# A change to a kernel

A Trainium2 kernel in raw Bass. Each change is traced through the code before it is run; then its result is given, and at the end why.

## The inputs

From the reference program:

~~~python
D_MODEL = 1024
BATCH = 1
SEQ = 1024
DEPTH = 2
A_HEADS = 8
A_HEAD_DIM = 64
A_WIDTH = A_HEADS * A_HEAD_DIM
IDX_HEADS = 8
IDX_DIM = 64
TOPK_MAX = 256
Q_BLOCK = 128
REL_BUCKETS = 32
REL_MAX_DIST = 128
B_HEADS = 4
B_KEY_DIM = 64
B_VAL_DIM = 128
B_KEY_WIDTH = B_HEADS * B_KEY_DIM
B_VAL_WIDTH = B_HEADS * B_VAL_DIM
GATE_RANK = 16
GATE_NORMALIZER = 16.0
GLA_CHUNK = 64
LRU_WIDTH = D_MODEL
LRU_BLOCKS = 4
LRU_BLOCK_DIM = LRU_WIDTH // LRU_BLOCKS
CONV_WIDTH = 4
LRU_C = 8.0
EPS = 1e-6
N_EVEN = (DEPTH + 1) // 2
N_ODD = DEPTH // 2
EVEN_SPLIT_SIZES = (
    A_WIDTH, A_WIDTH, A_WIDTH, A_WIDTH,
    IDX_HEADS * IDX_DIM, IDX_DIM, IDX_HEADS,
    B_KEY_WIDTH, B_KEY_WIDTH, B_VAL_WIDTH,
    B_VAL_WIDTH, GATE_RANK,
)
EVEN_IN = sum(EVEN_SPLIT_SIZES)
MIX_WIDTH_EVEN = A_WIDTH + B_VAL_WIDTH
kernel_name = "hybrid_dsa_gla_rglru_sandwich"
_drawn_inputs = setup_inputs
def setup_inputs(seed: int = 0) -> dict:
    key = jax.random.key(seed)
    ks = jax.random.split(key, 20)
    f32 = jnp.float32
    def nrm(k, shape, scale):
        return jax.random.normal(k, shape, f32) * scale
    u = jax.random.uniform(ks[16], (N_ODD, LRU_WIDTH), f32, 0.9, 0.999)
    a0 = u ** (1.0 / LRU_C)
    return {
        'x': nrm(ks[0], (BATCH, SEQ, D_MODEL), 1.0),
        'rel_bias': nrm(ks[1], (REL_BUCKETS, A_HEADS), 0.2),
        'pre_norm': 1.0 + nrm(ks[2], (DEPTH, D_MODEL), 0.05),
        'post_norm': 1.0 + nrm(ks[3], (DEPTH, D_MODEL), 0.05),
        'even_w_in': nrm(ks[4], (N_EVEN, D_MODEL, EVEN_IN), D_MODEL ** -0.5),
        'even_gate_w2': nrm(ks[5], (N_EVEN, GATE_RANK, B_KEY_WIDTH), GATE_RANK ** -0.5),
        'even_gate_b2': nrm(ks[6], (N_EVEN, B_KEY_WIDTH), 0.1),
        'even_w_out': nrm(ks[7], (N_EVEN, MIX_WIDTH_EVEN, D_MODEL), MIX_WIDTH_EVEN ** -0.5),
        'odd_w_in': nrm(ks[8], (N_ODD, D_MODEL, 2 * LRU_WIDTH), D_MODEL ** -0.5),
        'odd_conv_w': nrm(ks[9], (N_ODD, CONV_WIDTH, LRU_WIDTH), CONV_WIDTH ** -0.5),
        'odd_conv_b': nrm(ks[10], (N_ODD, LRU_WIDTH), 0.02),
        'odd_w_a': nrm(ks[11], (N_ODD, LRU_BLOCKS, LRU_BLOCK_DIM, LRU_BLOCK_DIM), LRU_BLOCK_DIM ** -0.5),
        'odd_b_a': nrm(ks[12], (N_ODD, LRU_WIDTH), 0.02),
        'odd_w_x': nrm(ks[13], (N_ODD, LRU_BLOCKS, LRU_BLOCK_DIM, LRU_BLOCK_DIM), LRU_BLOCK_DIM ** -0.5),
        'odd_b_x': nrm(ks[14], (N_ODD, LRU_WIDTH), 0.02),
        'odd_lambda': jnp.log(a0) - jnp.log1p(-a0),
        'odd_w_out': nrm(ks[15], (N_ODD, LRU_WIDTH, D_MODEL), LRU_WIDTH ** -0.5),
    }
def setup_inputs(seed=0):
    import zlib
    import numpy as np
    out = dict(_drawn_inputs(seed))
    spreads = {}
    factors = {'rel_bias': 3.087, 'odd_b_a': 22.387, 'odd_b_x': 8.0}
    for name, (base, spread) in spreads.items():
        noise = np.random.default_rng([zlib.crc32(name.encode()), seed]).standard_normal(out[name].shape)
        drawn = base * np.exp(spread * noise) if base else spread * noise
        out[name] = __import__('jax').numpy.asarray(drawn.astype(out[name].dtype))
    for name, factor in factors.items():
        out[name] = (out[name] * factor).astype(out[name].dtype)
    return out
~~~

## The kernel

This version passes the check below. Parts that the changes do not touch are left out, as marked.

~~~python
from contextlib import ExitStack, contextmanager
import numpy as np
import concourse.bass as bass
from concourse import mybir
F32 = mybir.dt.float32
F32R = mybir.dt.float32r
BF16 = mybir.dt.bfloat16
I32 = mybir.dt.int32
ALU = mybir.AluOpType
ACT = mybir.ActivationFunctionType
P = 128
T = 1024
D = 1024
NT = T // P
KD = D // P
HALF = 512
A_HEADS, A_DIM = 8, 64
PAIRS = A_HEADS // 2
TOPK = 256
B_HEADS, B_KEY, B_VAL = 4, 64, 128
# ... lines 21 to 37 left out
def pieces(w):
    return (1, w) if w <= HALF else (2, w // 2)
class Tally:
    def __init__(self, sem):
        self.sem, self.n = sem, 0
# ... lines 43 to 55 left out
def build(nc, x, rel_bias, pre_norm, post_norm, even_w_in, even_gate_w2, gate_b2, even_w_out,
          odd_w_in, odd_channels, odd_w_a, odd_w_x, odd_w_out, near_buckets, out):
    ctx = ExitStack()
    KB = 1024
    BASE = 16512
    R0, R1, R2, R3 = BASE, BASE + 64 * KB, BASE + 128 * KB, BASE + 168 * KB
    R4 = R3 + 39424
    def at(name, shape, dt, offset):
        return nc.alloc_sbuf_tensor_at(name, shape, dt, offset=offset)
    def dram(name, shape):
        return nc.dram_tensor(name, shape, F32).ap()
    def sem(name):
        return ctx.enter_context(nc.semaphore(name))
# ... lines 69 to 76 left out
    raw = at("raw", [P, 2, KD, P], F32, R2)
    raw_row = at("raw_row", [P, 2, D], F32, R2)
    wH = at("wH", [P, 4, KD, P], F32R, R2 + 8 * KB)
    wL = at("wL", [P, 4, KD, P], F32R, R2 + 24 * KB)
    xt0 = at("xt0", [P, 2, D], F32, R3)
    hn0 = at("hn0", [P, 2, D], F32, R3 + 8 * KB)
    wpre0 = at("wpre0", [P, D], F32, R3 + 16 * KB)
    junk0 = at("junk0", [P, D], BF16, R3 + 20 * KB)
    sqH = at("sqH", [P, 2, T], F32R, R3 + 22 * KB)
    sqL = at("sqL", [P, 2, T], F32R, R3 + 30 * KB)
    iqS = at("iqS", [P, A_HEADS, T], F32R, R1)
    ikH = at("ikH", [P, T], F32R, R1 + 32 * KB)
    ikL = at("ikL", [P, T], F32R, R1 + 36 * KB)
    rawm = at("rawm", [P, KD, P], F32, R1 + 40 * KB)
    mxH = at("mxH", [P, KD, P], F32R, R1 + 44 * KB)
    mxL = at("mxL", [P, KD, P], F32R, R1 + 48 * KB)
    relu = at("relu", [P, 2, T], F32, R1 + 52 * KB)
    iwblr = at("iwblr", [P, T], F32, R1 + 60 * KB)
    reltab = at("reltab", [BUCKETS, A_HEADS], F32, R1)
    nbt = at("nbt", [BUCKETS, 3 * P], F32, R1 + 1 * KB)
    brow = at("brow", [A_HEADS, 3 * P], F32, R1 + 3 * KB)
    w2 = at("w2", [P, 2, P], F32, R1 + 42 * KB)
    sc_off, o1 = {}, 0
    for qb in QBS:
        sc_off[qb] = o1
        o1 += (qb + 1) * P
    score = at("score", [P, o1], F32, R3)
    low_mask = at("low_mask", [P, 3 * P], F32, R3 + o1 * 4)
    nearm = at("nearm", [P, NT, NEAR], BF16, R3 + (o1 + 3 * P) * 4)
    score16 = at("score16", [P, o1], BF16, R3 + (o1 + 3 * P) * 4 + 4 * KB)
    v = at("v", [P, NT, A_HEADS * A_DIM], F32, R3 + (o1 + 3 * P) * 4 + 4 * KB)
    def score_of(qb):
        return score[:, sc_off[qb]:sc_off[qb] + (qb + 1) * P]
    def mask_of(qb):
        return score_of(qb) if qb in QBS else low_mask[:, qb * P:(2 * qb + 1) * P]
# ... lines 112 to 117 stand in the diff
    rej = at("rej", [P, 6], I32, SM + 32)
    cnt = at("cnt", [P, 6], F32, SM + 64)
    need = at("need", [P, 6], F32, SM + 96)
    bit_i = at("bit_i", [P, 32], I32, SM + 128)
    bit_f = at("bit_f", [P, 32], I32, SM + 256)
    ones_bf = at("ones_bf", [P, T], BF16, R2 + 20 * KB)
    eqt = at("eqt", [P, T], BF16, R2 + 22 * KB)
    rank = at("rank", [P, T], F32, R1 + 36 * KB)
    junk1 = at("junk1", [P, 3, T], BF16, R1 + 43 * KB)
    kdec = at("kdec", [P, 2, T], F32, R1 + 49 * KB)
    g_a = at("g_a", [P, T], F32, R1 + 36 * KB)
    g_b = at("g_b", [P, T], F32, R2 + 32 * KB)
    g_b1 = at("g_b1", [P, T], F32, R2 + 36 * KB)
    g_c = at("g_c", [P, T], F32, R2 + 20 * KB)
    kn = at("kn", [P, 2, 2, P], F32, R1 + 60 * KB)
    g_d = at("g_d", [P, T], F32, R1 + 32 * KB)
    gjunk = at("gjunk", [P, B_HEADS, B_VAL], BF16, R2 + 19 * KB)
    reset = at("reset", [P, T], BF16, R2 + 16 * KB)
    tri = at("tri", [P, P], I32, R2 + 18 * KB)
    tri_f = at("tri_f", [P, P], F32, R2 + 18 * KB + 512)
    att = at("att", [P, 2, B_HEADS, P], F32, R2 + 32 * KB)
    state = at("state", [P, 4, 2, B_VAL], F32, R2 + 36 * KB)
    g_st = at("g_st", [P, 2, B_HEADS * B_VAL], F32, R1 + 32 * KB)
    qS = at("qS", [P, 2, T], F32R, R1 + 16 * KB)
    kSH = at("kSH", [P, 2, T], F32R, R1 + 24 * KB)
    kSL = at("kSL", [P, 2, T], F32R, R1 + 32 * KB)
    prob = at("prob", [P, 2, T], F32, R1 + 40 * KB)
    pT = at("pT", [P, 2, HALF], F32, R1 + 48 * KB)
    near = at("near", [P, 2, NEAR], F32, R1 + 52 * KB)
    stH = at("stH", [P, 2, T], F32R, R2 + 16 * KB)
# ... lines 148 to 156 stand in the diff
    tmp1 = at("tmp1", [P, 2, D], F32, R3 + 8 * KB)
    hn1 = at("hn1", [P, 2, D], F32, R3 + 16 * KB)
    junk2 = at("junk2", [P, D], BF16, R3 + 24 * KB)
    wpre1 = at("wpre1", [P, D], F32, R3 + 26 * KB)
    wpost = at("wpost", [P, D], F32, R3 + 33280)
    h1H = at("h1H", [P, KD, T], F32R, R1 + 16 * KB)
    h1L = [at("h1L0", [P, KD // 2, T], F32R, R1), at("h1L1", [P, KD // 2, T], F32R, R1 + 48 * KB)]
    gw_raw = at("gw_raw", [P, 2, 2, 2 * P], F32, R3)
    gwH = at("gwH", [P, 2, 2, 2 * P], F32R, R3 + 4 * KB)
    gwL = at("gwL", [P, 2, 2, 2 * P], F32R, R3 + 8 * KB)
    t_r = at("t_r", [P, T], F32, R3 + 12 * KB)
    t_i = at("t_i", [P, T], F32, R3 + 16 * KB)
    t_a = at("t_a", [P, T], F32, R3 + 20 * KB)
    t_t = at("t_t", [P, T], F32, R3 + 24 * KB)
    silu_g = at("silu_g", [P, 2, T], F32, R0 + 56 * KB)
    xr = at("xr", [P, T + 4], F32, R3 + 28 * KB)
    w2oH = at("w2oH", [P, KD, D], F32R, R1)
    w2oL = at("w2oL", [P, KD, D], F32R, R1 + 32 * KB)
    ysH = at("ysH", [P, 2, KD, P], F32R, R2 + 16 * KB)
    ysL = at("ysL", [P, 2, KD, P], F32R, R2 + 32 * KB)
    xt2 = at("xt2", [P, 2, D], F32, R3)
    tmp2 = at("tmp2", [P, 2, D], F32, R3 + 8 * KB)
    junk3 = at("junk3", [P, D], BF16, R3 + 16 * KB)
# ... lines 180 to 192 left out
    ps = ctx.enter_context(nc.psum_tensor("ps", [P, 8, HALF], F32))
    bias_d = dram("bias_d", [A_HEADS, P, 3 * P])
    gate_d = dram("gate_d", [KD, P, T])
    gla_d = dram("gla_d", [T, B_HEADS * B_VAL])
# ... lines 197 to 201 left out
    C_BQK, C_BV, C_AG, C_BG, C_AV, C_PAIR, C_WOE, C_ODD, C_WOO = 4, 8, 12, 16, 20, 24, 32, 40, 56
    def dst_slot(c):
        return c % 2 if C_AV <= c < C_WOE else c % 4
    Q_IQ, Q_MIX, Q_IW, Q_BQK, Q_BV, Q_AG, Q_BG, Q_GATE, Q_AV, Q_PAIR = 0, 8, 10, 11, 19, 35, 43, 51, 55, 71
    def used_up(c):
# ... lines 207 to 210 left out
        if c < C_AG:
            return Q_BV + NT * ((c - C_BV) // 2 + 1)
        if c < C_AV:
            return Q_AG + 2 * (c - C_AG) + 2
        return Q_AV + NT * ((c - C_AV) // 2 + 1)
# ... lines 216 to 222 left out
    proj_full, proj_high, proj_free = sem("proj_full"), sem("proj_high"), sem("proj_free")
    bias_sum, bias_row, bias_out = sem("bias_sum"), sem("bias_row"), sem("bias_out")
    iq_stacked = [sem("iq_stacked0"), sem("iq_stacked1")]
    ik_stacked = sem("ik_stacked")
    sc_full, relu_done, acc_done, diag_done, upper_done = (sem(n) for n in ("sc_full", "relu_done", "acc_done", "diag_done", "upper_done"))
    mask_ready, mask_low, near_base = sem("mask_ready"), sem("mask_low"), sem("near_base")
    gate_out = [sem("gate_out0"), sem("gate_out1")]
    w2_in = sem("w2_in")
    gla_const, ln_ready, cum_ready, exp_ready, decs_ready = (sem(n) for n in ("gla_const", "ln_ready", "cum_ready", "exp_ready", "decs_ready"))
    kn_full, kn_ready, att_full, att_ready, u_full, st_ready, o_full, o_out, gla_norm, gla_scaled = (
        sem(n) for n in ("kn_full", "kn_ready", "att_full", "att_ready", "u_full", "st_ready", "o_full", "o_out", "gla_norm", "gla_scaled"))
    gla_root, upper_used = sem("gla_root"), sem("upper_used")
    gla_out = [sem("gla_out0"), sem("gla_out1")]
    stacked = [sem("stacked0"), sem("stacked1")]
    near_in = [sem("near_in0"), sem("near_in1")]
# ... lines 238 to 244 stand in the diff
    rms1_ready, h1_ready, h1_turned, h1h_done, h1l_done = (sem(n) for n in ("rms1_ready", "h1_ready", "h1_turned", "h1h_done", "h1l_done"))
    par_in, lam_1, lam_3 = sem("par_in"), sem("lam_1"), sem("lam_3")
    gw_in, gw_hi, gw_lo, gw_used = sem("gw_in"), sem("gw_hi"), sem("gw_lo"), sem("gw_used")
    xr_ready, conv_done, xch_done, xcl_done = sem("xr_ready"), sem("conv_done"), sem("xch_done"), sem("xcl_done")
    odd_full, xr_pad, sgg_done, silu_g_done = sem("odd_full"), sem("xr_pad"), sem("sgg_done"), sem("silu_g_done")
    gate_full, gate_sig, decay_done, tanh_done, ratio_done, mult_done, y_done = (
        sem(n) for n in ("gate_full", "gate_sig", "decay_done", "tanh_done", "ratio_done", "mult_done", "y_done"))
    x2_in, o2_out = [sem("x2_in0"), sem("x2_in1")], [sem("o2_out0"), sem("o2_out1")]
    ys_hi, ys_lo, mix2_full, post2_rms, post2_done, x2_ready = (sem(n) for n in ("ys_hi", "ys_lo", "mix2_full", "post2_rms", "post2_done", "x2_ready"))
    dve_step, act_step, pool_step, pe_step = sem("dve_step"), sem("act_step"), sem("pool_step"), sem("pe_step")
    S_BANK = [2, 4]
# ... lines 256 to 267 left out
    def _(sp):
        def load_raw(c):
            if c >= 2:
                sp.wait_ge(w_lo, c - 1)
            starts = {0: IQ, C_BQK: BQ, C_BV: BV, C_AG: AG, C_BG: BG, C_AV: AV}
# ... lines 273 to 303 left out
        for c in range(4):
            load_raw(c + 2)
            sp.wait_ge(proj_free, 2 * c + 2)
            for e in range(2):
                lo, hi = slice(0, 64), slice(64, P)
                src = slice(64 * e, 64 * e + 64)
                sp.dma_start(iqS[lo, 2 * c + e, :].bitcast(F32), sqH[src, c % 2, :].bitcast(F32)).then_inc(iq_stacked[c % 2], 16)
                sp.dma_start(iqS[hi, 2 * c + e, :].bitcast(F32), sqL[src, c % 2, :].bitcast(F32)).then_inc(iq_stacked[c % 2], 16)
        sp.wait_ge(proj_free, Q_IW)
        sp.dma_start(ikH[64:P, :].bitcast(F32), ikH[0:64, :].bitcast(F32)).then_inc(ik_stacked, 16)
        sp.dma_start(ikL[64:P, :].bitcast(F32), ikL[0:64, :].bitcast(F32)).then_inc(ik_stacked, 16)
        sp.wait_ge(mixed_lo, 1)
        sp.dma_start(w2[IW_BLR_AT:IW_BLR_AT + RANK, :, :], even_gate_w2[0].rearrange("r (a c) -> r a c", a=2)).then_inc(w2_in, 16)
        for c in range(6, C_AG + 3):
# ... lines 318 to 324 stand in the diff
        load_raw(C_AV + 2)
        load_raw(C_AV + 3)
        load_raw(C_PAIR)
        load_raw(C_PAIR + 1)
        for t in range(NT):
            sp.wait_ge(gla_scaled, t + 1)
            sp.dma_start(gla_d[t * P:(t + 1) * P, :], g_st[:, t % 2, :]).then_inc(gla_out[t % 2], 16)
        sp.dma_start(odd_par, odd_channels).then_inc(par_in, 16)
        for p in range(PAIRS):
            load_raw(C_PAIR + 2 * p + 2)
            load_raw(C_PAIR + 2 * p + 3)
            if p == 0:
# ... lines 337 to 340 left out
            sp.wait_ge(proj_free, Q_PAIR + 4 * p + 4)
            for e in range(2):
                if p:
                    sp.wait_ge(s_full, NU * (p - 1) + NT * (e + 1))
                src = slice(64 * e, 64 * e + 64)
                for dst, half in ((qS[0:64, e, :], stH[src, 0, :]), (qS[64:P, e, :], stL[src, 0, :]),
                                  (kSH[0:64, e, :], stH[src, 1, :]), (kSH[64:P, e, :], stH[src, 1, :]),
                                  (kSL[0:64, e, :], stL[src, 1, :]), (kSL[64:P, e, :], stL[src, 1, :])):
                    sp.dma_start(dst.bitcast(F32), half.bitcast(F32)).then_inc(stacked[e], 16)
                if p:
                    sp.wait_ge(near_ready, NU * (p - 1) + NT * (e + 1))
                sp.dma_start(near[:, e, :], bass.AP(tensor=bias_d.tensor, offset=(2 * p + e) * P * 3 * P + P - 1,
                                                    ap=[[3 * P - 1, P], [1, NEAR]])).then_inc(near_in[e], 16)
        for k in range(2, KD):
# ... lines 355 to 376 stand in the diff
                sp.wait_ge(x1_ready, u + 1)
                sp.dma_start(x1_d[u * P:(u + 1) * P, :], xt1[:, u % 2, :]).then_inc(x1_out[u % 2], 16)
        for e in range(2):
            sp.wait_ge(x1_out[e], 16 * NT // 2)
        sp.wait_ge(h1_ready, NT)
        def load_gates(n):
            for g, w in enumerate((odd_w_a, odd_w_x)):
                sp.dma_start(gw_raw[:, g, :, :], w[0, n].rearrange("(k p) e -> p k e", p=P)).then_inc(gw_in, 16)
        load_gates(0)
        for n in range(LRU_BLOCKS):
            for j in range(4):
                c = C_ODD + 4 * n + j + 2
# ... lines 389 to 406 left out
    def _(pool):
        def low(c):
            pool.wait_ge(w_hi, c + 1)
            if C_WOE <= c < C_ODD or c >= C_WOO:
                k = c - (C_WOE if c < C_ODD else C_WOO)
                hi, lo = (woH, woL) if c < C_ODD else (w2oH, w2oL)
                pool.tensor_tensor(lo[:, k, :], raw_row[:, c % 2, :], hi[:, k, :].bitcast(F32), ALU.subtract).then_inc(w_lo, 1)
            else:
                s = dst_slot(c)
                pool.tensor_tensor(wL[:, s, :, :], raw[:, c % 2, :, :], wH[:, s, :, :].bitcast(F32), ALU.subtract).then_inc(w_lo, 1)
# ... lines 417 to 424 left out
        for c in range(4):
            low(c)
        pool.wait_ge(mixed_hi, 1)
        pool.tensor_tensor(mxL[:, :, :], rawm[:, :, :], mxH[:, :, :].bitcast(F32), ALU.subtract).then_inc(mixed_lo, 1)
        low(4)
        low(5)
# ... lines 431 to 433 left out
            pool.affine_select(out=diag, in_=diag, compare_op=ALU.is_ge, fill=NEG, base=0,
                               pattern=[[-1, P]], channel_multiplier=1).then_inc(diag_done, 1)
            pool.wait_ge(diag_done, n + 1)
            pool.tensor_copy(score16[:, sc_off[qb]:sc_off[qb] + (qb + 1) * P],
                             score_of(qb).bitcast(BF16)[:, 1:2 * (qb + 1) * P:2]).then_inc(upper_done, 1)
            if n == 0:
                pool.memset(low_mask[:, :], 0.0).then_inc(pool_step, 1)
                pool.wait_ge(pool_step, 2)
                for b in range(2):
                    pool.affine_select(out=mask_of(b), in_=mask_of(b), compare_op=ALU.is_ge, fill=NEG, base=b * P,
                                       pattern=[[-1, (b + 1) * P]], channel_multiplier=1).then_inc(mask_low, 1)
        pool.iota(bit_f[:, 0:BITS], pattern=[[-1, BITS]], base=127 + BITS - 1, channel_multiplier=0).then_inc(mask_low, 1)
# ... lines 446 to 453 stand in the diff
        pool.wait_ge(pool_step, 4)
        pool.memset(reset[:, 0:T:CHUNK], 0.0).then_inc(gla_const, 1)
        pool.affine_select(out=tri_f[:, :], in_=tri_f[:, :], compare_op=ALU.is_gt, fill=1.0, base=0,
                           pattern=[[-1, P]], channel_multiplier=1).then_inc(pool_step, 1)
        pool.wait_ge(pool_step, 5)
        pool.memset(tri_f[0:64, 64:P], 0.0).then_inc(pool_step, 1)
        pool.wait_ge(pool_step, 6)
        pool.tensor_copy(tri[:, :], tri_f[:, :]).then_inc(gla_const, 1)
        for c in range(C_AV, C_PAIR):
            low(c)
        pool.wait_ge(decs_ready, 2)
        pool.memset(att[:, :, :, :], 0.0).then_inc(gla_const, 1)
        pool.memset(state[:, 0, :, :], 0.0).then_inc(gla_const, 1)
        pool.memset(ones_bf[:, :], 1.0).then_inc(gla_const, 1)
        low(C_PAIR)
        low(C_PAIR + 1)
        for t in range(NT + 1):
# ... lines 471 to 474 left out
            if t:
                u = t - 1
                pool.wait_ge(gla_norm, u + 1)
                gn = g_st[:, u % 2, :].rearrange("p (h n) -> p h n", h=B_HEADS)
                rs = grstd[:, u * B_HEADS:(u + 1) * B_HEADS].unsqueeze(2).to_broadcast([P, B_HEADS, B_VAL])
                pool.tensor_tensor(gn, gn, rs, ALU.mult).then_inc(gla_scaled, 1)
# ... lines 481 to 489 left out
            pool.wait_ge(s_masked, NU * p + u + 1)
            dst = mask_of(qb)[:, (qb + 1) * P - w:]
            pool.tensor_tensor(dst, nearm[:, qb, NEAR - w:NEAR], near[:, e, NEAR - w:NEAR], ALU.add).then_inc(near_ready, 1)
        with rounds(pool, PAIRS - 1) as p:
            for u in range(NU):
                near_bias(p, u)
                if u == 0:
                    low_pair(C_PAIR + 2 * p + 2, 0)
                if u == 4:
                    low_pair(C_PAIR + 2 * p + 3, 1)
        for u in range(NU):
# ... lines 501 to 509 stand in the diff
            pool.wait_ge(ms_hi, t + 1)
            if t >= 2:
                pool.wait_ge(mix_full, t - 1)
            pool.tensor_tensor(msL[:, t % 2, :, :], mixT[:, :, t * P:(t + 1) * P], msH[:, t % 2, :, :].bitcast(F32),
                               ALU.subtract).then_inc(ms_lo, 1)
        def low_odd(c, s):
            pool.wait_ge(w_hi, c + 1)
            pool.tensor_tensor(wL[:, s, :, :], raw[:, s % 2, :, :], wH[:, s, :, :].bitcast(F32), ALU.subtract).then_inc(w_lo, 1)
        def low_gates(n):
            pool.wait_ge(gw_hi, n + 1)
            pool.tensor_tensor(gwL[:, :, :, :], gw_raw[:, :, :, :], gwH[:, :, :, :].bitcast(F32), ALU.subtract).then_inc(gw_lo, 1)
# ... lines 521 to 530 left out
        for k in range(KD):
            low(C_WOO + k)
# ... lines 533 to 539 left out
    def _(act):
        def high(c):
            act.wait_ge(raw_in[c % 2], 16 * (c // 2 + 1))
            if C_WOE <= c < C_ODD or c >= C_WOO:
                k = c - (C_WOE if c < C_ODD else C_WOO)
                if c < C_ODD:
                    act.wait_ge(proj_full, Q_PAIR + 4 * PAIRS)
                else:
                    act.wait_ge(odd_full, 5 + 8 * LRU_BLOCKS)
                act.activation((woH if c < C_ODD else w2oH)[:, k, :], raw_row[:, c % 2, :], ACT.Copy).then_inc(w_hi, 1)
                return
            if 4 <= c < C_PAIR + 2:
                act.wait_ge(proj_full, used_up(c - (4 if c < C_AV + 2 else 2)))
            act.activation(wH[:, dst_slot(c), :, :], raw[:, c % 2, :, :], ACT.Copy).then_inc(w_hi, 1)
# ... lines 554 to 570 left out
        for t in range(NT):
# ... lines 572 to 575 left out
            act.activation(hH[:, :, t * P:(t + 1) * P], ps[:, b:b + 2, :].rearrange("p b (k n) -> p (b k) n", n=P),
                           ACT.Copy).then_inc(hh_done, 1)
# ... lines 578 to 581 left out
            if t == 5:
                act.wait_ge(bias_sum, 1)
                act.activation(brow[:, :], ps[0:A_HEADS, 7, 0:3 * P], ACT.Copy).then_inc(bias_row, 1)
        for c in range(4):
            if c + 2 < 4:
                high(c + 2)
            elif c == 2:
                act.wait_ge(mixed_in, 32)
                act.wait_ge(mixed_pad, 2)
                act.activation(mxH[:, :, :], rawm[:, :, :], ACT.Copy).then_inc(mixed_hi, 1)
# ... lines 592 to 595 left out
            for hf in range(2):
                act.wait_ge(proj_full, 2 * c + hf + 1)
                act.activation(sqH[:, c % 2, hf * HALF:(hf + 1) * HALF], ps[:, hf, :], ACT.Copy).then_inc(proj_high, 1)
        high(5)
        for hf in range(2):
            cols = slice(hf * HALF, (hf + 1) * HALF)
            act.wait_ge(proj_full, Q_MIX + hf + 1)
            act.activation(iwblr[0:A_HEADS, cols], ps[64:64 + A_HEADS, hf, :], ACT.Copy)
            act.activation(iwblr[IW_BLR_AT:IW_BLR_AT + RANK, cols], ps[IW_BLR_AT:IW_BLR_AT + RANK, hf, :], ACT.Copy)
            act.activation(ikH[0:64, cols], ps[0:64, hf, :], ACT.Copy).then_inc(proj_high, 1)
# ... lines 606 to 616 left out
        for c in range(C_BQK, C_BV):
            high(c + 2)
            for hf in range(2):
                q = Q_BQK + 2 * (c - C_BQK) + hf
                act.wait_ge(proj_full, q + 1)
                act.activation(bqk[:, c - C_BQK, hf * HALF:(hf + 1) * HALF], ps[:, q % 2, :], ACT.Copy).then_inc(proj_free, 1)
        for s in range(2):
            high(C_BV + 2 * s + 2)
            high(C_BV + 2 * s + 3)
            for t in range(NT):
                q = Q_BV + NT * s + t
                act.wait_ge(proj_full, q + 1)
                act.activation(bv[:, t, s * NEAR:(s + 1) * NEAR], ps[:, q % 2, 0:NEAR], ACT.Copy).then_inc(proj_free, 1)
        for c in range(C_AG, C_AV):
            if c + 2 < C_AV + 2:
                high(c + 2)
            for hf in range(2):
                q = Q_AG + 2 * (c - C_AG) + hf
# ... lines 635 to 641 stand in the diff
                q = Q_GATE + 2 * pr + hf
                act.wait_ge(proj_full, q + 1)
                act.activation(g_l[:, hf * HALF:(hf + 1) * HALF], ps[:, q % 2, :], ACT.Identity, bias=b2[:, pr:pr + 1]).then_inc(proj_free, 1)
            act.wait_ge(proj_free, Q_GATE + 2 * pr + 2)
            own(act.activation(g_n[:, :], g_l[:, :], ACT.Abs))
            own(act.activation(g_n[:, :], g_n[:, :], ACT.Exp, scale=-1.0))
            act.activation(g_n[:, :], g_n[:, :], ACT.Ln, bias=onet).then_inc(ln_ready, 1)
        def av_out(s, t):
            q = Q_AV + NT * s + t
            act.wait_ge(proj_full, q + 1)
            act.activation(v[:, t, s * NEAR:(s + 1) * NEAR], ps[:, q % 2, 0:NEAR], ACT.Copy).then_inc(proj_free, 1)
        act.wait_ge(upper_used, 1)
        for t in range(NT):
            av_out(0, t)
        high(C_AV + 2)
        high(C_AV + 3)
# ... lines 658 to 669 left out
        for t in range(NT + 1):
            if t < NT:
# ... lines 672 to 674 left out
                act.activation(kn[:, t % 2, :, :], ps[:, t % 2, 0:2 * P].rearrange("p (a n) -> p a n", a=2), ACT.Copy).then_inc(kn_ready, 1)
            if t:
# ... lines 677 to 683 left out
                act.activation(g_st[:, u % 2, :], ps[:, b, :], ACT.Copy)
                for h in range(B_HEADS):
                    ins = act.activation(gjunk[:, h, :], ps[:, b, h * B_VAL:(h + 1) * B_VAL], ACT.Square,
                                         accum_out=gssq[:, u * B_HEADS + h:u * B_HEADS + h + 1])
                ins.then_inc(o_out, 1)
                act.wait_ge(o_out, u + 1)
                four = slice(u * B_HEADS, (u + 1) * B_HEADS)
                act.activation(grms[:, four], gssq[:, four], ACT.Sqrt, bias=epst, scale=1.0 / B_VAL).then_inc(gla_root, 1)
# ... lines 692 to 696 left out
        def split_pair(f):
            j, hf = divmod(f, 2)
            act.activation(stH[:, j, hf * HALF:(hf + 1) * HALF], ps[:, 0, :], ACT.Copy, scale=LOGIT_SCALE[j]).then_inc(proj_high, 1)
# ... lines 700 to 702 left out
        def high_pair(c, s, p):
            act.wait_ge(raw_in[s], 16 * (C_PAIR // 2 + p + 2))
            act.wait_ge(proj_full, Q_PAIR + 2 * (c - C_PAIR - 1))
            act.activation(wH[:, s, :, :], raw[:, s, :, :], ACT.Copy).then_inc(w_hi, 1)
        def attention(p, last):
            for u in range(NU + 1):
# ... lines 709 to 720 left out
                if not last and u >= 4 and u % 4 == 0:
                    f = u // 4 - 1
                    if f == 0:
                        for e in range(2):
                            act.wait_ge(stacked[e], 96 * p + 96)
                    act.wait_ge(proj_full, Q_PAIR + 4 * p + 4 + f + 1)
                    split_pair(f)
                if u:
                    for g in per_unit[u - 1]:
                        first, m = TURNS[g]
                        act.wait_ge(turn_full, 3 + NG * p + g + 1)
                        act.wait_ge(pv_done, NG * p + g + 1)
                        act.activation(pT[:, g % 2, 0:m * P], ps[:, (1, 6)[g % 2], 0:m * P], ACT.Copy).then_inc(turn_out, 1)
# ... lines 734 to 744 stand in the diff
        def split_mix(t):
            if t >= 2:
                act.wait_ge(mix_full, t - 1)
            act.activation(msH[:, t % 2, :, :], mixT[:, :, t * P:(t + 1) * P], ACT.Copy).then_inc(ms_hi, 1)
        split_mix(0)
        split_mix(1)
        for t in range(NT + 1):
            if t < NT:
                b = S_BANK[t % 2]
                act.wait_ge(mix_full, t + 1)
                own(act.activation(junk2[:, :].rearrange("p (b w) -> p b w", b=2), ps[:, b:b + 2, :], ACT.Square, accum_out=ssq[:, t:t + 1]))
# ... lines 756 to 759 left out
                square(t, xt1[:, t % 2, :], ssq, junk2)
                root(t, ssq, rms1_ready)
            if t:
                u = t - 1
                act.wait_ge(h1_turned, u + 1)
                act.activation(h1H[:, :, u * P:(u + 1) * P], ps[:, 6:8, :].rearrange("p b (k n) -> p (b k) n", n=P),
                               ACT.Copy).then_inc(h1h_done, 1)
        act.wait_ge(xr_pad, 1)
        def high_odd(c, s, n):
            act.wait_ge(odd_full, 3 + 2 * (c - C_ODD - 2))
            act.activation(wH[:, s, :, :], raw[:, s % 2, :, :], ACT.Copy).then_inc(w_hi, 1)
        def gates_of(n, j):
            J = 2 * n + j
            act.wait_ge(y_done, J + 2)
            for g, dst, bias in ((0, t_r, bias_a), (1, t_i, bias_x)):
                act.wait_ge(gate_full, 1 + 4 * n + 2 * j + g + 1)
                b = S_BANK[g]
                act.activation(dst[:, :].rearrange("p (b w) -> p b w", b=2), ps[:, b:b + 2, :], ACT.Sigmoid,
# ... lines 778 to 784 left out
        def xr_of(n, j):
            for hf in range(2):
                act.wait_ge(odd_full, 5 + 8 * n + 2 * j + hf + 1)
                act.wait_ge(conv_done, 1 + 2 * n + j)
                act.activation(xr[:, 3 + hf * HALF:3 + (hf + 1) * HALF], ps[:, hf, :], ACT.Copy).then_inc(xr_ready, 1)
        def xch_of(n, j):
            act.wait_ge(gate_full, 1 + 4 * n)
            act.wait_ge(conv_done, 1 + 2 * n + j + 1)
            act.activation(xcH[:, j, :], xc[:, j, :], ACT.Copy).then_inc(xch_done, 1)
# ... lines 794 to 797 left out
        def gate_weights(n):
            act.wait_ge(gw_in, 32 * n + 32)
            act.wait_ge(gate_full, 1 + 4 * n)
            act.activation(gwH[:, :, :, :], gw_raw[:, :, :, :], ACT.Copy).then_inc(gw_hi, 1)
# ... lines 802 to 804 left out
        def silu_of(n, j):
            act.wait_ge(y_done, 2 * n + j + 1)
            for hf in range(2):
                act.wait_ge(odd_full, 5 + 8 * n + 4 + 2 * j + hf + 1)
                act.activation(silu_g[:, j, hf * HALF:(hf + 1) * HALF], ps[:, hf, :], ACT.Sigmoid).then_inc(sgg_done, 1)
# ... lines 810 to 853 left out
        def split_y(t):
            if t >= 2:
                act.wait_ge(mix2_full, t - 1)
            act.activation(ysH[:, t % 2, :, :], y[:, :, t * P:(t + 1) * P], ACT.Copy).then_inc(ys_hi, 1)
# ... lines 858 to 867 left out
    def _(dve):
# ... lines 869 to 878 left out
        for t in range(NT + 1):
            if t < NT:
# ... lines 881 to 884 left out
                dve.scalar_tensor_tensor(hn0[:, t % 2, :], xt0[:, t % 2, :], rstd[:, t:t + 1], wpre0[:, :],
                                         ALU.mult, ALU.mult).then_inc(h_ready, 1)
# ... lines 887 to 893 left out
        for c in range(4):
            for hf in range(2):
                cols = slice(hf * HALF, (hf + 1) * HALF)
                dve.wait_ge(proj_high, 2 * c + hf + 1)
                dve.tensor_tensor(sqL[:, c % 2, cols], ps[:, hf, :], sqH[:, c % 2, cols].bitcast(F32), ALU.subtract).then_inc(proj_free, 1)
        for hf in range(2):
            cols = slice(hf * HALF, (hf + 1) * HALF)
            dve.wait_ge(proj_high, Q_MIX + hf + 1)
            dve.tensor_tensor(ikL[0:64, cols], ps[0:64, hf, :], ikH[0:64, cols].bitcast(F32), ALU.subtract).then_inc(proj_free, 1)
        dve.wait_ge(proj_full, Q_IW + 1)
        dve.tensor_scalar(wq[:, :, :].rearrange("p t h -> p (t h)"), ps[:, Q_IW % 2, 0:NT * A_HEADS], float(np.float32(8 ** -0.5)), A_DIM ** -0.5,
                          ALU.mult, ALU.mult).then_inc(proj_free, 1)
        dve.wait_ge(proj_free, Q_IW + 1)
        n = 0
        for qb in QBS:
            w = (qb + 1) * P
            for h in range(A_HEADS):
                dve.wait_ge(relu_done, n + 1)
                if h == 0:
                    dve.tensor_scalar(score_of(qb), relu[:, n % 2, 0:w], wq[:, qb, h:h + 1], None, ALU.mult).then_inc(acc_done, 1)
                else:
                    dve.wait_ge(acc_done, n)
                    dve.scalar_tensor_tensor(score_of(qb), relu[:, n % 2, 0:w], wq[:, qb, h:h + 1], score_of(qb),
                                             ALU.mult, ALU.add).then_inc(acc_done, 1)
# ... lines 918 to 933 left out
        own(dve.tensor_scalar(rej[:, :], cnt[:, :], float(TOPK), -1.0, ALU.is_lt, ALU.mult))
        own(dve.tensor_scalar(cand[:, :], rej[:, :], 1 << 30, None, ALU.bitwise_xor))
        def settle(g, i, more):
            cols = slice(3 * g, 3 * g + 3)
            own(dve.tensor_scalar(rej[:, cols], cnt[:, cols], float(TOPK), bitf[:, i], ALU.is_lt, ALU.mult))
# ... lines 939 to 963 left out
        own(dve.tensor_scalar(need[:, :], cnt[:, :], -1.0, float(TOPK), ALU.mult, ALU.add))
        def make_mask(qb):
# ... lines 966 to 968 left out
            own(dve.tensor_tensor_scan(rank[:, 0:w], ones_bf[:, 0:w], eqt[:, 0:w], 0.0, ALU.mult, ALU.add))
            own(dve.scalar_tensor_tensor(rank[:, 0:w], rank[:, 0:w], need[:, j:j + 1], eqt[:, 0:w], ALU.is_le, ALU.mult))
            own(dve.scalar_tensor_tensor(rank[:, 0:w], score_of(qb), th, rank[:, 0:w], ALU.is_gt, ALU.add))
            dve.tensor_scalar(mask_of(qb), rank[:, 0:w], -1.0, -NEG, ALU.add, ALU.mult).then_inc(mask_ready, 1)
        dve.wait_ge(gla_const, 1)
        for hf in range(2):
            dve.wait_ge(gate_out[hf], 16 * KD)
        for pr in range(2):
# ... lines 977 to 979 left out
            dve.tensor_tensor_scan(g_c[:, :], reset[:, :], g_l[:, :], 0.0, ALU.mult, ALU.add).then_inc(cum_ready, 1)
# ... lines 981 to 986 left out
            dve.scalar_tensor_tensor(bqk[:, pr, :], bqk[:, pr, :], B_KEY ** -0.5, g_a[:, :], ALU.mult, ALU.mult)
            dve.wait_ge(exp_ready, 3 * pr + 2)
            dve.tensor_tensor(kdec[:, pr, :], bqk[:, 2 + pr, :], g_b[:, :], ALU.mult)
            dve.wait_ge(exp_ready, 3 * pr + 3)
            dve.tensor_tensor(bqk[:, 2 + pr, :], bqk[:, 2 + pr, :], g_d[:, :], ALU.mult).then_inc(decs_ready, 1)
        dve.wait_ge(gla_const, 5)
        def norm_of(t):
            dve.wait_ge(gla_root, t + 1)
            four = slice(t * B_HEADS, (t + 1) * B_HEADS)
            dve.reciprocal(grstd[:, four], grms[:, four]).then_inc(gla_norm, 1)
        for t in range(NT):
# ... lines 998 to 1001 left out
            dve.copy_predicated(att[:, t % 2, :, :], tri[:, :].unsqueeze(1).to_broadcast([P, B_HEADS, P]),
                                ps[:, b, :].rearrange("p (h n) -> p h n", h=B_HEADS)).then_inc(att_ready, 1)
            for c in (2 * t, 2 * t + 1):
# ... lines 1005 to 1011 left out
                for pr in range(2):
                    for e in range(2):
                        rows = slice(64 * e, 64 * e + 64)
                        ins = dve.scalar_tensor_tensor(state[rows, (c + 1) % 4, pr, :], state[rows, c % 4, pr, :],
                                                       decay[rows, pr, c:c + 1],
                                                       ps[rows, 6 + c % 2, pr * 2 * B_VAL + e * B_VAL:pr * 2 * B_VAL + (e + 1) * B_VAL],
                                                       ALU.mult, ALU.add)
# ... lines 1019 to 1028 left out
        own(dve.tensor_tensor(lam_e, lam_e, lam_p, ALU.mult))
        own(dve.tensor_tensor(lam_z, lam_e, lam_e, ALU.mult))
        own(dve.tensor_scalar(lam_p, lam_z, 1.0 / 17, 1.0 / 15, ALU.mult, ALU.add))
        for d in (13, 11, 9, 7, 5, 3, 1):
            own(dve.tensor_tensor(lam_p, lam_p, lam_z, ALU.mult))
            own(dve.tensor_scalar(lam_p, lam_p, 1.0 / d, None, ALU.add))
        own(dve.scalar_tensor_tensor(lam_p, lam_p, 2.0, lam_e, ALU.mult, ALU.mult))
        own(dve.tensor_scalar(lam_n, lam, -1.0, 0.0, ALU.mult, ALU.max))
        own(dve.tensor_tensor(lam_p, lam_p, lam_n, ALU.add))
        own(dve.tensor_scalar(lam_n, lam_p, -LRU_C, None, ALU.mult))
        dve.tensor_scalar(lam_p, lam_p, LRU_C, None, ALU.mult).then_inc(lam_3, 1)
        def low_pair_result(f):
            j, hf = divmod(f, 2)
            cols = slice(hf * HALF, (hf + 1) * HALF)
            dve.scalar_tensor_tensor(stL[:, j, cols], ps[:, 0, :], LOGIT_SCALE[j], stH[:, j, cols].bitcast(F32),
                                     ALU.mult, ALU.subtract).then_inc(proj_free, 1)
# ... lines 1045 to 1047 left out
        def attention(p, last):
            for u in range(NU + 2):
                s = u % 2
                if u < NU:
# ... lines 1052 to 1066 left out
                    dve.tensor_scalar(nmx[:, s:s + 1], mx[:, s:s + 1], -1.0, None, ALU.mult).then_inc(max_ready, 1)
# ... lines 1068 to 1071 left out
                if 1 <= u <= NU:
                    dve.wait_ge(exp_done, NU * p + u)
                    r = (u - 1) % 4
                    own(dve.reciprocal(rl[:, r:r + 1], lsum[:, r:r + 1]))
                if u >= 2:
                    e, qb = UNITS[u - 2]
                    r = (u - 2) % 4
                    dve.wait_ge(pv_done, 2 + NG * p + per_unit[u - 2][-1] + 1)
                    cols = a_nat[:, qb, :].rearrange("p (a e n) -> p a e n", e=2, n=A_DIM)[:, bass.ds(p, 1), e, :]
                    dve.tensor_scalar(cols, ps[:, 7:8, e * A_DIM:(e + 1) * A_DIM], rl[:, r:r + 1], None, ALU.mult).then_inc(out_done, 1)
        with rounds(dve, PAIRS - 1, (steps, NU)) as p:
            attention(p, False)
# ... lines 1084 to 1093 stand in the diff
            dve.wait_ge(full_rms, t + 1)
            own(dve.reciprocal(rstd[:, t:t + 1], rms[:, t:t + 1]))
            if wait_out is not None:
                wait_out()
            dve.scalar_tensor_tensor(tmp[:, t % 2, :].rearrange("p (b w) -> p b w", b=2), ps[:, b:b + 2, :], rstd[:, t:t + 1],
                                     wpost[:, :].rearrange("p (b w) -> p b w", b=2), ALU.mult, ALU.mult).then_inc(posts, 1)
            dve.wait_ge(posts, t + 1)
            dve.wait_ge(x_in_sems[t % 2], 16 * (t // 2 + 1))
            dst = xt if wait_out is None else tmp
            dve.tensor_tensor(dst[:, t % 2, :], xt[:, t % 2, :], tmp[:, t % 2, :], ALU.add).then_inc(xs, 1)
        for t in range(NT + 1):
            if t < NT:
                after(t, post_rms, xt1, tmp1, x1_in, post_done, x1_ready)
# ... lines 1107 to 1110 left out
                dve.scalar_tensor_tensor(hn1[:, t % 2, :], xt1[:, t % 2, :], rstd[:, t:t + 1], wpre1[:, :],
                                         ALU.mult, ALU.mult).then_inc(h1_ready, 1)
# ... lines 1113 to 1122 left out
        def convolve(n, j):
            J = bass.ds(2 * n + j, 1)
            dve.wait_ge(xr_ready, 4 * n + 2 * j + 2)
            own(dve.tensor_scalar(xc[:, j, :], xr[:, 0:T], conv_w[:, J, 0], conv_b[:, J], ALU.mult, ALU.add))
            for i in range(1, 4):
                ins = dve.scalar_tensor_tensor(xc[:, j, :], xr[:, i:i + T], conv_w[:, J, i], xc[:, j, :], ALU.mult, ALU.add)
# ... lines 1129 to 1132 left out
        def split_and_silu(n):
# ... lines 1134 to 1136 left out
            for j in range(2):
                for hf in range(2):
                    cols = slice(hf * HALF, (hf + 1) * HALF)
                    dve.wait_ge(sgg_done, 4 * n + 2 * j + hf + 1)
                    dve.tensor_tensor(silu_g[:, j, cols], ps[:, hf, :], silu_g[:, j, cols], ALU.mult).then_inc(silu_g_done, 1)
        def recur(n, j):
            dve.wait_ge(tanh_done, 2 * n + j + 1)
            own(dve.tensor_tensor(t_r[:, :], t_a[:, :], t_a[:, :], ALU.mult))
            dve.scalar_tensor_tensor(t_t[:, :], t_r[:, :], 1.0, t_t[:, :], ALU.add, ALU.mult).then_inc(ratio_done, 1)
            dve.wait_ge(gate_sig, 1 + 4 * n + 2 * j + 2)
            own(dve.tensor_tensor(t_i[:, :], t_i[:, :], xc[:, j, :], ALU.mult))
            dve.wait_ge(mult_done, 2 * n + j + 1)
            own(dve.tensor_tensor(t_i[:, :], t_i[:, :], t_r[:, :], ALU.mult))
            dve.wait_ge(decay_done, 2 * n + j + 1)
            yt = y[:, bass.ds(2 * n + j, 1), :].rearrange("p a n -> p (a n)")
            own(dve.tensor_tensor_scan(yt, t_a[:, :], t_i[:, :], 0.0, ALU.mult, ALU.add))
            dve.tensor_tensor(yt, yt, silu_g[:, j, :], ALU.mult).then_inc(y_done, 1)
# ... lines 1154 to 1170 left out
    def _(pe):
# ... lines 1172 to 1180 left out
        def weights_first(bank, weights, hf, xs=(lambda k: hH[:, k, :], lambda k: hL[:, k, :]), ks=range(KD)):
            cols = slice(hf * HALF, (hf + 1) * HALF)
# ... lines 1183 to 1185 left out
        def column_chunk(c, s, q, parity):
            pe.wait_ge(w_lo, c + 1)
            for hf in range(2):
                pe.wait_ge(proj_free, q + hf - 1)
# ... lines 1190 to 1205 left out
        for c in range(4):
            pe.wait_ge(w_lo, c + 1)
            for hf in range(2):
                q = Q_IQ + 2 * c + hf
                pe.wait_ge(hl_done, 4 * hf + 4)
                if q >= 2:
                    pe.wait_ge(proj_free, q - 1)
                weights_first(hf, (wH[:, c], wL[:, c]), hf).then_inc(proj_full, 1)
        pe.wait_ge(mixed_lo, 1)
        for hf in range(2):
            pe.wait_ge(proj_free, Q_MIX + hf - 1)
            weights_first(hf, (mxH, mxL), hf).then_inc(proj_full, 1)
        pe.wait_ge(proj_free, Q_IW)
# ... lines 1219 to 1240 left out
        def tokens_first(slot, q0, parity, c0):
            pe.wait_ge(w_lo, c0 + 2)
            for t in range(NT):
                pe.wait_ge(proj_free, q0 + t - 1)
# ... lines 1245 to 1251 left out
        with rounds(pe, 2) as i:
            for j in range(4):
                column_chunk(C_AG + 4 * i + j, j, Q_AG + 8 * i + 2 * j, Q_AG % 2)
        pe.wait_ge(w2_in, 64)
        rank_rows = slice(IW_BLR_AT, IW_BLR_AT + RANK)
        for pr in range(2):
            for hf in range(2):
                q = Q_GATE + 2 * pr + hf
                pe.wait_ge(proj_free, q - 1)
                pe.matmul(ps[:, q % 2, :], w2[rank_rows, pr, :], iwblr[rank_rows, hf * HALF:(hf + 1) * HALF],
                          start=True, stop=True).then_inc(proj_full, 1)
        for s in range(2):
            tokens_first(0, Q_AV + NT * s, Q_AV % 2, C_AV + 2 * s)
        pe.wait_ge(proj_free, Q_PAIR)
        pe.wait_ge(decs_ready, 2)
        pe.wait_ge(gla_const, 5)
        for t in range(NT + 1):
# ... lines 1269 to 1294 left out
            if t:
# ... lines 1296 to 1300 left out
                for h in (0, 2, 1, 3):
                    cols = slice(h * B_VAL, (h + 1) * B_VAL)
# ... lines 1303 to 1316 left out
        for f in range(4):
            if f % 2 == 0:
                pe.wait_ge(w_lo, C_PAIR + f // 2 + 1)
            pe.wait_ge(proj_free, Q_PAIR + f)
# ... lines 1321 to 1323 left out
        def attention(p, last_pair):
            for u in range(NU + 2):
                if u < NU:
                    e, qb = UNITS[u]
                    if qb == 0:
                        pe.wait_ge(stacked[e], 96 * p + 96)
# ... lines 1330 to 1352 left out
                if not last_pair and 1 <= u <= NU:
                    f, part = divmod(u - 1, 4)
                    if part == 0:
                        if f % 2 == 0:
                            pe.wait_ge(w_lo, C_PAIR + 2 * p + 3 + f // 2)
                        pe.wait_ge(proj_free, Q_PAIR + 4 * p + 4 + f)
# ... lines 1359 to 1361 left out
        with rounds(pe, PAIRS - 1) as p:
            attention(p, False)
        attention(PAIRS - 1, True)
        pe.wait_ge(out_done, 1 + PAIRS * NU)
        for k in range(KD):
            if k == KD // 2:
                pe.wait_ge(g_back_in, 16)
            if k >= 2:
                pe.wait_ge(mix_done, k - 1)
            src = a_nat if k < KD // 2 else g_back
# ... lines 1372 to 1374 left out
            last.then_inc(mixT_full, 1)
        pe.wait_ge(mix_done, KD)
        pe.wait_ge(w_lo, C_ODD)
        def out_tile(t, s, mh, ml, woh, wol, lo_done, freed, full):
# ... lines 1379 to 1381 left out
            for hf in range(2):
                cols = slice(hf * HALF, (hf + 1) * HALF)
# ... lines 1384 to 1386 left out
        def turn_h1(t, s):
            pe.wait_ge(h1_ready, t + 1)
# ... lines 1389 to 1405 left out
        with rounds(pe, LRU_BLOCKS) as n:
# ... lines 1407 to 1416 left out
            for j in range(2):
                for g in range(2):
# ... lines 1419 to 1422 left out
                    for hf in range(2):
                        cols = slice(hf * HALF, (hf + 1) * HALF)
# ... lines 1425 to 1475 left out
~~~

## The check

Each version is built for the chip and then run in the instruction-level simulator with its race detector on. The run must end, and the outputs must be finite and agree with the reference within bounds. A version can fail by a data race, a semaphore race, a deadlock, NaN or inf, wrong values, a read of memory that it has not written, or a refusal by the build. The simulator fills memory that was never written with NaN and refuses most reads of bytes that still belong to an earlier tile.

## Change 1, to the kernel above

~~~diff
--- before.py
+++ after.py
@@ -112,6 +112,7 @@
     bqk = at("bqk", [P, 4, T], F32, R1)
     bv = at("bv", [P, NT, B_HEADS * B_VAL], F32, R1 + 16 * KB)
     gst = at("gst", [P, 2, HALF], F32, R1 + 32 * KB)
+    gsig = at("gsig", [P, 2, HALF], F32, R1 + 52 * KB)
     wq = at("wq", [P, NT, A_HEADS], F32, R1 + 40 * KB)
     SM = R1 + 40 * KB + 256
     cand = at("cand", [P, 6], I32, SM)
@@ -148,9 +149,9 @@
     stL = at("stL", [P, 2, T], F32R, R2 + 32 * KB)
     a_nat = at("a_nat", [P, NT, A_HEADS * A_DIM], F32, R1)
     mixT = at("mixT", [P, KD, T], F32, R1 + 16 * KB)
-    g_back = at("g_back", [P, NT, B_HEADS * B_VAL], F32, R3)
-    gt = at("gt", [P, 2, T], F32, R2 + 16 * KB)
-    sg = at("sg", [P, 2, T], F32, R2 + 32 * KB)
+    g_back = at("g_back", [P, NT, B_HEADS * B_VAL], F32,
+                R3 + (o1 + 3 * P) * 4 + 4 * KB)
+    gt = [at("gt0", [P, 2, T], F32, R2 + 16 * KB), at("gt1", [P, 2, T], F32, R2 + 32 * KB)]
     msH = at("msH", [P, 2, KD, P], F32R, R2 + 16 * KB)
     msL = at("msL", [P, 2, KD, P], F32R, R2 + 32 * KB)
     xt1 = at("xt1", [P, 2, D], F32, R3)
@@ -238,7 +239,7 @@
     near_ready, s_full, s_masked, max_ready, exp_done = (sem(n) for n in ("near_ready", "s_full", "s_masked", "max_ready", "exp_done"))
     turn_full, turn_out, pv_done, out_done = sem("turn_full"), sem("turn_out"), sem("pv_done"), sem("out_done")
     gt_in = [sem("gt_in0"), sem("gt_in1")]
-    g_back_in, sig_done, silu_done, mixT_full, mix_done = (sem(n) for n in ("g_back_in", "sig_done", "silu_done", "mixT_full", "mix_done"))
+    g_back_in, gate_silu, mixT_full, mix_done = (sem(n) for n in ("g_back_in", "gate_silu", "mixT_full", "mix_done"))
     row_in, units_begun = sem("row_in"), sem("units_begun")
     ms_hi, ms_lo, mix_full, post_rms, post_done, x1_ready = (sem(n) for n in ("ms_hi", "ms_lo", "mix_full", "post_rms", "post_done", "x1_ready"))
     x1_in, x1_out = [sem("x1_in0"), sem("x1_in1")], [sem("x1_out0"), sem("x1_out1")]
@@ -318,7 +319,7 @@
             load_raw(c)
         for c in range(C_AG, C_AV):
             for hf in range(2):
-                sp.wait_ge(proj_free, Q_AG + 2 * (c - C_AG) + hf + 1)
+                sp.wait_ge(gate_silu, 2 * (c - C_AG) + hf + 1)
                 sp.dma_start(gate_d[c - C_AG, :, hf * HALF:(hf + 1) * HALF], gst[:, hf, :]).then_inc(gate_out[hf], 16)
             if c + 3 < C_AV + 2:
                 load_raw(c + 3)
@@ -355,22 +356,26 @@
             load_raw(C_WOE + k)
         load_raw(C_ODD)
         load_raw(C_ODD + 1)
+        def load_gate(k):
+            sp.dma_start(gt[k // 2 % 2][:, k % 2, :], gate_d[k]).then_inc(gt_in[k % 2], 16)
+        for e in range(2):
+            sp.wait_ge(stacked[e], 96 * PAIRS)
+        for k in range(4):
+            load_gate(k)
         sp.wait_ge(out_done, 1 + PAIRS * NU)
         sp.dma_start(g_back[:, :, :], gla_d.rearrange("(t p) n -> p t n", p=P)).then_inc(g_back_in, 16)
+        for t in range(2):
+            sp.dma_start(xt1[:, t % 2, :], x[0, t * P:(t + 1) * P, :]).then_inc(x1_in[t % 2], 16)
+        for k in range(4, KD):
+            sp.wait_ge(mix_done, k - 3)
+            load_gate(k)
+        sp.wait_ge(mix_done, KD)
         sp.dma_start(wpost[:, :], row(post_norm[0])).then_inc(row_in, 16)
-        for e in range(2):
-            sp.wait_ge(stacked[e], 96 * PAIRS)
-        for k in range(KD):
-            if k >= 2:
-                sp.wait_ge(silu_done, k - 1)
-            sp.dma_start(gt[:, k % 2, :], gate_d[k]).then_inc(gt_in[k % 2], 16)
-        sp.wait_ge(mix_done, KD)
         sp.dma_start(wpre1[:, :], row(pre_norm[1])).then_inc(row_in, 16)
         for t in range(NT + 2):
-            if t < NT:
-                if t >= 2:
-                    sp.wait_ge(x1_out[t % 2], 16 * (t // 2))
-                    sp.wait_ge(h1_ready, t - 1)
+            if 2 <= t < NT:
+                sp.wait_ge(x1_out[t % 2], 16 * (t // 2))
+                sp.wait_ge(h1_ready, t - 1)
                 sp.dma_start(xt1[:, t % 2, :], x[0, t * P:(t + 1) * P, :]).then_inc(x1_in[t % 2], 16)
             if t >= 1 and t - 1 < NT:
                 u = t - 1
@@ -446,8 +451,14 @@
         pool.wait_ge(mask_low, 2)
         pool.tensor_copy(nearm[:, 0, P:NEAR], mask_of(0)).then_inc(near_base, 1)
         pool.tensor_copy(nearm[:, 1, :], mask_of(1)).then_inc(near_base, 1)
-        for c in range(6, C_AV):
+        for c in range(6, C_AG + 2):
             low(c)
+        for c in range(C_AG, C_AV):
+            if c + 2 < C_AV:
+                low(c + 2)
+            for hf in range(2):
+                pool.wait_ge(proj_free, Q_AG + 2 * (c - C_AG) + hf + 1)
+                pool.tensor_tensor(gst[:, hf, :], gst[:, hf, :], gsig[:, hf, :], ALU.mult).then_inc(gate_silu, 1)
         pool.wait_ge(proj_full, Q_GATE)
         pool.memset(tri_f[:, :], 0.0).then_inc(pool_step, 1)
         pool.memset(reset[:, :], 1.0).then_inc(pool_step, 1)
@@ -501,9 +512,6 @@
             near_bias(PAIRS - 1, u)
             if u % 2:
                 low(C_WOE + u // 2)
-        for k in range(KD):
-            pool.wait_ge(sig_done, k + 1)
-            pool.tensor_tensor(sg[:, k % 2, :], gt[:, k % 2, :], sg[:, k % 2, :], ALU.mult).then_inc(silu_done, 1)
         low(C_ODD)
         low(C_ODD + 1)
         for t in range(NT):
@@ -635,7 +643,8 @@
                 act.wait_ge(proj_full, q + 1)
                 if c > C_AG:
                     act.wait_ge(gate_out[hf], 16 * (c - C_AG))
-                act.activation(gst[:, hf, :], ps[:, q % 2, :], ACT.Copy).then_inc(proj_free, 1)
+                act.activation(gst[:, hf, :], ps[:, q % 2, :], ACT.Copy)
+                act.activation(gsig[:, hf, :], ps[:, q % 2, :], ACT.Sigmoid).then_inc(proj_free, 1)
         act.wait_ge(proj_full, Q_GATE)
         for pr, g_l, g_n in ((0, g_a, g_b), (1, kdec[:, 1, :], g_b1)):
             for hf in range(2):
@@ -734,11 +743,6 @@
         with rounds(act, PAIRS - 1) as p:
             attention(p, False)
         attention(PAIRS - 1, True)
-        for k in range(KD):
-            act.wait_ge(gt_in[k % 2], 16 * (k // 2 + 1))
-            if k >= 2:
-                act.wait_ge(mix_done, k - 1)
-            act.activation(sg[:, k % 2, :], gt[:, k % 2, :], ACT.Sigmoid).then_inc(sig_done, 1)
         high(C_ODD)
         high(C_ODD + 1)
         act.wait_ge(mix_done, KD)
@@ -1084,10 +1088,10 @@
         attention(PAIRS - 1, True)
         for k in range(KD):
             dve.wait_ge(mixT_full, k + 1)
-            dve.wait_ge(silu_done, k + 1)
+            dve.wait_ge(gt_in[k % 2], 16 * (k // 2 + 1))
             b = S_BANK[k % 2]
             dve.tensor_tensor(mixT[:, k, :].rearrange("p (b w) -> p b w", b=2), ps[:, b:b + 2, :],
-                              sg[:, k % 2, :].rearrange("p (b w) -> p b w", b=2), ALU.mult).then_inc(mix_done, 1)
+                              gt[k // 2 % 2][:, k % 2, :].rearrange("p (b w) -> p b w", b=2), ALU.mult).then_inc(mix_done, 1)
         dve.wait_ge(row_in, 32)
         def after(t, full_rms, xt, tmp, x_in_sems, posts, xs, wait_out=None):
             b = S_BANK[t % 2]
~~~

### Trace

1. Diff, in order.
   - `gsig` is new at R1+52 KB, `[P, 2, HALF]` F32.
   - `g_back` moves to the offset of `v`. `gt` becomes two buffers, at R2+16 KB and R2+32 KB. `sg` goes.
   - `gate_silu` replaces `sig_done` and `silu_done`.
   - SP: the stores to `gate_d` wait on `gate_silu`. Four gate loads are issued before the `out_done` wait. The first two `xt1` loads move up, and `wpost` moves after `mix_done`.
   - Pool: `low` is interleaved with in-place multiplies of `gst` by `gsig`. The late silu loop goes.
   - ACT: Copy and Sigmoid on one PSUM bank, with one increment. The late sigmoid loop goes.
   - DVE: the mix waits on `gt_in` and reads `gt`.

2. Does the new gate loop block? There are 8 chunks, c = 12..19, and 16 `gate_silu` increments.
   - First trip: Pool has finished `low(13)` and runs `low(14)`, which needs `high(14)`. SP loaded chunk 14 in `range(6, C_AG + 3)`. ACT then fills `gst` and `gsig`, and Pool waits for `proj_free` 36 and 37.
   - Middle, c = 16: `low(18)` needs raw chunk 18. SP loads it in its c = 15 trip, after `gate_silu` 8, with `w_lo` 17 given by `low(16)` in Pool's c = 14 trip.
   - Last: no `low` for c = 18 or 19. ACT's `high(21)` at c = 19 needs raw 21, loaded in SP's c = 18 trip after `gate_silu` 14 and `w_lo` 20. `low(19)` ran in Pool's c = 17 trip. No cycle forms.

3. Reuse of `gst` and `gsig` within the loop: before chunk c, ACT waits for `gate_out[hf]` at 16*(c-12). That store was issued only after the previous chunk's `gate_silu`, so the earlier multiply has ended. For PSUM, the increment sits on the second activation of a strict FIFO engine, so the bank is released after both reads.

4. Who owns R1+52..56 KB before the loop? `relu[:, 0, :]` covers exactly those bytes. DVE's score accumulation reads it. Pool edits the diagonal of each score block before `low(6)`, but its wait is in lines left out. PE needs `w_lo` 13 for the first gate chunk, so ACT's first Sigmoid follows that Pool work. The printed lines show no fault here.

5. Who owns those bytes after the loop? `kdec` starts at R1+49 KB, 8 KB long: row 0 is 49..53, row 1 is 53..57. Both rows meet `gsig`.
   - Row 0 is written by DVE after `dve.wait_ge(gate_out[hf], 16 * KD)`. Those stores follow `gate_silu` 15 and 16, so the `gsig` reads are over.
   - Row 1 is first written by ACT: the pair `(1, kdec[:, 1, :], g_b1)` makes `g_l` that row, and `act.activation(g_l[:, hf * HALF:...], ..., ACT.Identity, ...)` writes 53..55 KB at hf = 0 and 55..57 KB at hf = 1.

6. Is that ACT write ordered after Pool's last reads of `gsig`?
   - At c = 19 ACT waited for `gate_out[hf]` >= 112, which covers multiplies only through chunk 18. ACT then writes `gsig` for chunk 19, and `proj_free` reaches 50 and 51.
   - Pool's chunk 19 multiplies read `gsig[:, 0, :]` (52..54 KB) and `gsig[:, 1, :]` (54..56 KB), giving `gate_silu` 15 and 16.
   - ACT goes on with `act.wait_ge(proj_full, Q_GATE)`, the pr = 0 work, then `proj_full` 54 for pr = 1.
   - PE's gate matmuls wait for `w2_in` and for `proj_free`. Its newest `w_lo` wait is 20, raised by Pool in trip c = 17, before the chunk 19 multiplies. The `proj_free` increments there come from ACT itself.
   - The printed SP increment of `w2_in` precedes SP's gate loop. The other increments are in lines left out; SP's and ACT's left-out lines before this point also precede their chunk 19 work.
   - ACT's `own` calls concern its own results. No printed ACT wait names `gate_silu`, and none names the last `gate_out`.
   
   ACT's write of 53..56 KB is therefore unordered with Pool's two last multiplies. The separation is only elapsed time: ACT does the two Identities, Abs, Exp and Ln of pr = 0 first. The old code had no Pool reader there.

7. Does the late load have its own trouble? `gt0` and `gt1` cover `stH` and `stL`. SP waits for `stacked[e]` at 96*PAIRS = 384, the total of every copy out of them, so the old data is spent.

   The four loads then go out without a wait between them: `gt_in[0]` takes k = 0 and k = 2, `gt_in[1]` takes k = 1 and k = 3. DVE waits only for 16 at k = 0. The Trainium skill's DMA page states that two DMAs in flight on one semaphore can fill each other's counts, so 16 may be reached with parts of k = 0 still missing. `mixT_full` and `out_done` carry no completion of these loads. The wait can be met by the wrong increments: a semaphore race. For k = 4, `mix_done` 1 orders the reuse of the buffer, but k = 2 may still be in flight on the same semaphore.

8. `g_back` space: o1 = 33*128 = 4224, so the offset is (4224+384)*4+4096 = 22528 bytes, with the end at 38912, below 39424. The load follows `out_done`, when `v` and the masks are spent. `xt1` is R3..8 KB, outside it. `wpost` (33280) and `wpre1` are loaded only after `mix_done` KD, when PE has read `g_back`. `hn1` overlaps its first 2 KB and is written after the mixes. These hold.

9. `gate_d` is read back after `stacked` 384. `stacked` needs pair data, and PE's pair stage waits on `decs_ready` 2, which DVE gives after `gate_out` 128 on both halves. The DRAM write precedes the read.

10. Weighing: two faults stand. The overlap of `gsig` with `kdec[:, 1, :]` is met in the gate stage, well before the shared `gt_in` counts at the mix. It is missing from the order on every schedule, even where values would come out right. The semaphore fault is the second candidate. The forecast is a data race between ACT's Identity write and Pool's chunk 19 multiply.

Verdict before the run: it fails with a data race (chance of passing: 4 in 100).

### Result

The version failed with a data race.

~~~text
RaceCondition: Single-core race (core 0)
WRITE(kdec_99) without proper synchronization with prior op READ(gsig_87) which is Pool instruction #65, but this WRITE is only synchronized with Pool instructions through #64.
Prior Instruction I-681 :  PL TensorTensor wait:S[proj_free]>=50 out=[dt.float32@gst_86_set:[[1024, 128], [1, 512]]] in=[dt.float32@gst_86_set:[[1024, 128], [1, 512]], dt.float32@gsig_87_set:[[1024, 128], [1, 512]]] op=AluOpType.mult  update:S[gate_silu]++1
Current Instruction I-1386 : ACT Activation wait:S[proj_full]>=54 out=[dt.float32@kdec_99_set+1024:[[2048, 128], [1, 512]]] in=[dt.float32@ps_set+512:[[4096, 128], [1, 512]], dt.float32@small_154_set+35:[[200, 128], [1, 1]], 1, 0] func=ActivationFunctionType.Identity  update:S[proj_free]++1
~~~

## Trying a fix

Step 6 found it: I-1386 is the pr = 1, hf = 0 Identity into kdec row 1; I-681, Pool #65, is chunk 19's hf = 0 multiply reading gsig (50 = 35+14+0+1). ACT needs gate_silu 16. Step 7's shared gt_in counts need one semaphore per gate slot.

~~~diff
--- before.py
+++ after.py
@@ -239,5 +239,5 @@
     near_ready, s_full, s_masked, max_ready, exp_done = (sem(n) for n in ("near_ready", "s_full", "s_masked", "max_ready", "exp_done"))
     turn_full, turn_out, pv_done, out_done = sem("turn_full"), sem("turn_out"), sem("pv_done"), sem("out_done")
-    gt_in = [sem("gt_in0"), sem("gt_in1")]
+    gt_in = [sem("gt_in0"), sem("gt_in1"), sem("gt_in2"), sem("gt_in3")]
     g_back_in, gate_silu, mixT_full, mix_done = (sem(n) for n in ("g_back_in", "gate_silu", "mixT_full", "mix_done"))
     row_in, units_begun = sem("row_in"), sem("units_begun")
@@ -358,5 +358,5 @@
         load_raw(C_ODD + 1)
         def load_gate(k):
-            sp.dma_start(gt[k // 2 % 2][:, k % 2, :], gate_d[k]).then_inc(gt_in[k % 2], 16)
+            sp.dma_start(gt[k // 2 % 2][:, k % 2, :], gate_d[k]).then_inc(gt_in[k % 4], 16)
         for e in range(2):
             sp.wait_ge(stacked[e], 96 * PAIRS)
@@ -647,4 +647,5 @@
                 act.activation(gsig[:, hf, :], ps[:, q % 2, :], ACT.Sigmoid).then_inc(proj_free, 1)
         act.wait_ge(proj_full, Q_GATE)
+        act.wait_ge(gate_silu, 2 * (C_AV - C_AG))
         for pr, g_l, g_n in ((0, g_a, g_b), (1, kdec[:, 1, :], g_b1)):
             for hf in range(2):
@@ -1089,5 +1090,5 @@
         for k in range(KD):
             dve.wait_ge(mixT_full, k + 1)
-            dve.wait_ge(gt_in[k % 2], 16 * (k // 2 + 1))
+            dve.wait_ge(gt_in[k % 4], 16 * (k // 4 + 1))
             b = S_BANK[k % 2]
             dve.tensor_tensor(mixT[:, k, :].rearrange("p (b w) -> p b w", b=2), ps[:, b:b + 2, :],
~~~

Count 16 covers both chunk 19 multiplies, and Pool needs nothing from ACT beyond proj_free 51, already given, so the wait cannot block. Each gate slot now counts alone; load k = 4 follows mix_done 1, hence DVE's wait on that semaphore. Two more semaphores are taken, one net over the passing kernel. The remaining risk is an overlap hidden in left-out lines, notably for the earlier gate and xt1 loads. A pass is likely. Chance of passing: 85 in 100.

The patched version passed the check.

The run passes, so the ordered `gsig` reuse is confirmed; the patched version was not run on a chip. The patch cures both faults and keeps the change. Its ACT wait stands before both gate trips though of ACT's writes there only those of pr = 1 fall on the bytes of `gsig`, which gives up the overlap of the pr = 0 work with Pool's last multiplies. The `gt_in` hunks were not tested alone, so the run does not prove that they were needed.

## Why change 1 failed

Bytes may be overwritten only when every earlier read of them is ordered before the write. For a reader on another engine that order has to come through semaphores, by a direct wait or by a chain of waits. The rule rests on the code and the run's message. Before the change these bytes had no Pool reader in the gate stage, so ACT needed no wait for one.

The Trainium skill's architecture page says that engines run in parallel and meet only through semaphores, so a late Pool multiply on a chip could read ACT's new values. How often that would happen was not measured.

The trace in hindsight. The forecast was right. Steps 5 and 6 decided it: the byte ranges, then the writer, the reader and the missing wait, and they hold. The left-out lines matter in step 4 (Pool's wait on the score blocks), step 6 (the other `w2_in` increments) and step 8 (33 blocks assumes `QBS`, which is not printed). The message bears out step 6's reading that no hidden line orders the pair. It says nothing of step 7's shared `gt_in` counts: that fault was not run separately. The patched version does not have it, since with four semaphores only k and k+4 share one, and load k+4 is issued only after `mix_done` k+1, which DVE gives after its wait for load k.

To carry over. When a new scratch buffer brings another engine in as a reader, list every later tensor on the same bytes, including slices used under a local name such as `g_l`, and find the wait, or the chain of waits, by which each writer on a different engine learns of the last read, not the one before it.
